# A change to a kernel

A Trainium2 kernel in Tile for eight cores. Each change is traced through the code before it is run; then its result is given, and at the end why.

## The inputs

From the reference program:

~~~python
D_MODEL = 1024
BATCH = 1
SEQ = 512
DEPTH = 2
SB_HEADS = 8
SB_HEAD_DIM = 64
SB_WIDTH = SB_HEADS * SB_HEAD_DIM
DIFF_HEADS = 4
DIFF_QK_DIM = 64
DIFF_V_DIM = 2 * DIFF_QK_DIM
DIFF_QK_WIDTH = DIFF_HEADS * 2 * DIFF_QK_DIM
DIFF_V_WIDTH = DIFF_HEADS * DIFF_V_DIM
ROPE_THETA = 500000.0
ROT_DIM = DIFF_QK_DIM // 4
Q_BLOCK = 128
IN_COLS = 3 * SB_WIDTH + 2 * DIFF_QK_WIDTH + DIFF_V_WIDTH + 2 * D_MODEL
PEER_HEADS = 8
PEER_N_KEYS = 128
PEER_N_EXPERTS = PEER_N_KEYS * PEER_N_KEYS
PEER_TOPK = 16
PEER_QUERY_DIM = 256
PEER_HALF_DIM = PEER_QUERY_DIM // 2
PEER_CHUNK = 128
NORM_EPS = 1e-6
kernel_name = "hybrid_sb_diffattn_peer_adaln"
_drawn_inputs = setup_float32
def setup_float32(seed: int = 0) -> dict:
    key = jax.random.key(0)
    ks = jax.random.split(key, 20)
    f32 = jnp.float32
    D = D_MODEL
    nrm = lambda k, shape, s: jax.random.normal(k, shape, f32) * s
    return {
        "x": nrm(ks[0], (BATCH, SEQ, D), 1.0),
        "c": nrm(ks[1], (BATCH, D), 1.0),
        "norm1_g": 1.0 + nrm(ks[2], (DEPTH, D), 0.02),
        "norm2_g": 1.0 + nrm(ks[3], (DEPTH, D), 0.02),
        "ada_w": nrm(ks[4], (DEPTH, D, 6 * D), 0.5 * D ** -0.5),
        "ada_b": nrm(ks[5], (DEPTH, 6 * D), 0.02),
        "w_in": nrm(ks[6], (DEPTH, D, IN_COLS), D ** -0.5),
        "gate_b": nrm(ks[7], (DEPTH, 2 * D), 0.02),
        "diff_lambda": nrm(ks[8], (DEPTH, 4, DIFF_QK_DIM), 0.1),
        "diff_subln_g": 1.0 + nrm(ks[9], (DEPTH, DIFF_V_DIM), 0.02),
        "w_branch_sb": nrm(ks[10], (DEPTH, SB_WIDTH, D), SB_WIDTH ** -0.5),
        "w_branch_diff": nrm(ks[11], (DEPTH, DIFF_V_WIDTH, D), DIFF_V_WIDTH ** -0.5),
        "w_out": nrm(ks[12], (DEPTH, D, D), D ** -0.5),
        "peer_wq": nrm(ks[13], (DEPTH, D, PEER_HEADS * PEER_QUERY_DIM), D ** -0.5),
        "peer_subkeys": nrm(ks[14], (DEPTH, PEER_HEADS, 2, PEER_N_KEYS, PEER_HALF_DIM), PEER_HALF_DIM ** -0.5),
        "peer_u": nrm(ks[15], (DEPTH, PEER_N_EXPERTS, D), D ** -0.5),
        "peer_v": nrm(ks[16], (DEPTH, PEER_N_EXPERTS, D), 1.0),
        "final_g": 1.0 + nrm(ks[17], (D,), 0.02),
    }
def setup_float32(seed=0):
    import zlib
    import numpy as np
    out = dict(_drawn_inputs(seed))
    spreads = {}
    factors = {'gate_b': 4.031, 'diff_subln_g': 3.279, 'final_g': 2.872}
    for name, (base, spread) in spreads.items():
        noise = np.random.default_rng([zlib.crc32(name.encode()), seed]).standard_normal(out[name].shape)
        drawn = base * np.exp(spread * noise) if base else spread * noise
        out[name] = __import__('jax').numpy.asarray(drawn.astype(out[name].dtype))
    for name, factor in factors.items():
        out[name] = (out[name] * factor).astype(out[name].dtype)
    return out
def setup_inputs():
    return {k: jnp.asarray(v).astype(jnp.bfloat16) for k, v in setup_float32(0).items()}
~~~

## The kernel

This version passes the check below. Parts that the changes do not touch are left out, as marked.

~~~python
import math
import numpy as np
import ml_dtypes
import concourse.bass as bass
from concourse import mybir
from concourse.kernels.custom_comms.mesh import tile_mesh_allgather_device, tile_mesh_alltoall_device
F32 = mybir.dt.float32
BF = mybir.dt.bfloat16
FH = mybir.dt.float16
I32 = mybir.dt.int32
ACT = mybir.ActivationFunctionType
ALU = mybir.AluOpType
AX = mybir.AxisListType
GROUPS = [list(range(8))]
EIGHT = ("core_a", "core_b", "hbm")
EPS = 1e-6
NEG = -1e30
def input_shard_spec():
    return {
        "x": (None, EIGHT, None),
        "c": (None, EIGHT),
        "ada_w": (None, EIGHT, None),
        "peer_wq": (None, None, EIGHT),
        "peer_subkeys": (None, EIGHT, None, None, None),
        "peer_u": (None, EIGHT, None),
        "peer_v": (None, EIGHT, None),
    }
# ... lines 28 to 43 left out
    sel = np.zeros((2, 128, 64))
# ... lines 45 to 60 left out
    code = [16 * a + b for a, b in pairs]
    assert len(code) == 54
    ii = np.broadcast_to(np.concatenate([np.arange(128), np.array(code), np.zeros(10)]).astype(np.int32)[None, :],
                         (128, 192)).copy()
    iox = np.broadcast_to(np.repeat(np.arange(128), 16)[None, :], (128, 2048)).astype(np.float16).copy()
    return cb, sel.astype(bf), cs, ii, iox
def kernel(tc, ins, outs):
# ... lines 68 to 70 left out
    sel_d = nc.inline_tensor(sel_np, name="c_sel")
    cs_d = nc.inline_tensor(cs_np, name="c_cs")
    ii_d = nc.inline_tensor(ii_np, name="c_ii")
    iox_d = nc.inline_tensor(iox_np, name="c_iox")
    pid = nc.sync.partition_id()
# ... lines 76 to 81 left out
    ):
        def ps(name, shape=(128, 512), dtype=F32, tag="ps"):
            return pp.tile(list(shape), dtype, name=name, tag=tag, bufs={"ps": 4, "pa": 2, "pg": 2}[tag])
        def after(later, earlier):
            tc.add_manual_dep(later.ins, earlier.ins.name,
                              mybir.DependencyInfo(mybir.DependencyClass.Sync, mybir.DependencyReason.DATA),
                              reason="bulk load behind exchange")
        def order(later, earlier):
            if earlier is not None:
                tc.add_manual_dep(later.ins, earlier.ins.name,
                                  mybir.DependencyInfo(mybir.DependencyClass.NoSync, mybir.DependencyReason.DATA),
                                  reason="program order")
        turn = [0]
        def stream():
            turn[0] += 1
            return f"s{turn[0] % 3}"
        def allgather(out, in_):
            tile_mesh_allgather_device(tc, out, in_, "R p f -> S p R f", replica_groups=GROUPS, stream=stream())
        def alltoall(out, in_):
            tile_mesh_alltoall_device(tc, out, in_, replica_groups=GROUPS, stream=stream())
        hist, flight = [], []
        def bulk(out, in_, gate=None, window=2.5):
            d = nc.sync.dma_start(out=out, in_=in_)
            if gate is not None:
                after(d, gate)
            if hist:
                order(d, hist[-1])
            hist.append(d)
            flight.append(2.0 * math.prod(out.shape) / 3.3e5 * (2 if out.shape[-1] < 256 else 1))
            ahead, j = 0.0, len(hist) - 2
            while j >= 0 and ahead + flight[j] < window:
                ahead += flight[j]
                j -= 1
            if j >= 0:
                after(d, hist[j])
            return d
        mms = []
        def pe(r):
            if mms:
                order(r, mms[-1])
            mms.append(r)
            return r
        def mm(*a, **k):
            return pe(nc.tensor.matmul(*a, **k))
        def transpose(*a):
            return pe(nc.tensor.transpose(*a))
        awA = ap.tile([128, 2048], BF, name="awA", tag="c0")
        nc.scalar.dma_start(out=awA[:], in_=ins["ada_w"][0, :, 0:2048])
        nc.scalar.preload_act_table_set("natural_log_exp_and_others")
        ccol = cp.tile([128, 1], BF, name="ccol")
        nc.sync.dma_start(out=ccol[:], in_=ins["c"][:, :].rearrange("o p -> p o"))
        cb = cp.tile([128, 10, 128], BF, name="cb")
        rows = cp.tile([32, 128], BF, name="rows")
        rows1 = cp.tile([16, 128], BF, name="rows1")
        xrow = tp.tile([64, 1024], BF, name="xrow", tag="f2k", bufs=4)
        nc.sync.dma_start(out=xrow[:], in_=ins["x"][0, :, :])
        nc.sync.dma_start(out=cb[:, 0:2, :], in_=cb_d[:, 0:256].rearrange("p (a b) -> p a b", a=2))
        arow = tp.tile([96, 128], BF, name="arow", bufs=1)
# ... lines 140 to 143 left out
        def add_rows(key, ap_):
            nonlocal off
            n = ap_.shape[0]
            bulk(rows[off:off + n, :], ap_)
            prow[key] = 16 + off
            off += n
        ident, ones, nones, negtri, keep_sb, mask_sb, mask_df, iota, swap, ones128 = (cb[:, k, :] for k in range(10))
        epsc = cp.tile([128, 1], F32, name="epsc")
        nc.vector.memset(epsc[:], EPS)
        onec = cp.tile([128, 1], F32, name="onec")
        nc.vector.memset(onec[:], 1.0)
        cact = cp.tile([128, 1], FH, name="cact")
        ce = tp.tile([128, 1], F32, name="ce")
# ... lines 157 to 162 left out
        sixty = cp.tile([128, 1], F32, name="sixty")
        nc.vector.memset(sixty[:], 60.0)
        cols = cp.tile([128, 64], F32, name="cols")
        def col(key, k=0, n=1):
            o = prow[key] + k
            return cols[:, o:o + n]
        modv = [cp.tile([128, 48], F32, name=f"modv{l}") for l in range(2)]
        adab = cp.tile([128, 96], F32, name="adab")
        gsh = {}
        mloc_op = []
        def ada_mm(l, t0, chunks):
            ps_m = ps("ps_m")
            t = 0
            for aw in chunks:
                for j in range(aw.shape[1] // 128):
                    mm(ps_m[:, t:t + 1], aw[:, j * 128:(j + 1) * 128], cact[:], start=True, stop=True)
                    t += 1
            mloc = cp.tile([128, t], F32, name=f"mloc{l}{t0}")
            mloc_op.append(nc.vector.tensor_copy(mloc[:], ps_m[:, 0:t]))
            mg = tp.tile([128, 8, t], F32, name="mpart", tag="f2k", bufs=4)
            allgather(mg[:], mloc[:])
            return l, t0, t, mg
        def ada_sum(l, t0, t, mg, behind=None):
            parts = [(l, t0, 0, t)] if t <= 48 else [(l, t0, 0, 48), (0, 40, 48, t)]
            for l_, t0, a, b in parts:
                n_ = t0 + b - a
                o = modv[l_][:, t0:n_]
                order(nc.vector.tensor_reduce(o, mg[:, :, a:b].rearrange("p r t -> p t r"), AX.X, ALU.add), behind)
                nc.vector.tensor_tensor(o, o, adab[:, 48 * l_ + t0:48 * l_ + n_], ALU.add)
        def mod(l, which):
            return modv[l][:, which * 8:(which + 1) * 8]
        def mod_gs(l, n):
            g_ = cp.tile([128, 8], F32, name=f"gs{l}{n}")
            r_ = nc.vector.scalar_tensor_tensor(g_[:], mod(l, 1 + 3 * n), 1.0, col(f"n{n + 1}", 8 * l, 8), ALU.add, ALU.mult)
            gsh[l, n] = g_[:], mod(l, 3 * n)
            return r_
# ... lines 199 to 202 left out
        xT = cp.tile([128, 8, 64], F32, name="xT", tag="xres", bufs=3)
        sqx = tp.tile([128, 8, 64], BF, name="sqx", tag="f1k", bufs=2)
# ... lines 205 to 211 left out
        def row_consts():
            ps_q = ps("ps_rowb", (128, 8, 128), BF)
            transpose(ps_q[:, 0, 0:off], rows[0:off, :], ident[0:off, 0:off])
            nc.scalar.activation(cols[:, 16:16 + off], ps_q[:, 0, 0:off], ACT.Copy)
        gbrow = tp.tile([4, 128], BF, name="gbrow", bufs=1)
        gbc = cp.tile([128, 4], F32, name="gbc")
        def load_gb(gate):
            for l in range(2):
                bulk(gbrow[2 * l:2 * l + 2, :], ins["gate_b"][l, :].rearrange("(b c) -> b c", b=2)[:, bass.ds(pid * 128, 128)], gate)
        def gb_consts():
            pgb = ps("ps_gb", (128, 8, 128), BF)
            transpose(pgb[:, 0, 0:4], gbrow[:], ident[0:4, 0:4])
            nc.vector.tensor_scalar(gbc[:], pgb[:, 0, 0:4], 60.0, None, ALU.add)
        identh = cp.tile([128, 128], FH, name="identh")
        W = {}
        def load_w1(l, gate=None, part=8):
            w1 = wp.tile([128, 8, 704], BF, name="w1")
            wi = ins["w_in"][l, :, :]
            pieces = [(pid * 64 + 1536, 128, 64), (pid * 64 + 2048, 192, 64), (pid * 64, 0, 64), (pid * 64 + 512, 64, 64),
                      (pid * 64 + 1024, 512, 64), ((pid // 2) * 128 + 2560, 576, 128),
                      (pid * 128 + 3072, 256, 128), (pid * 128 + 4096, 384, 128)]
            for j, (so, do, n) in enumerate(pieces):
                if j == part:
                    W["w1g", l] = (w1, wi, pieces[4:])
                    break
                bulk(w1[:, :, do:do + n], wi[:, bass.ds(so, n)].rearrange("(k p) c -> p k c", p=128), gate)
            W["w1", l] = w1
        def load_q(l, gate=None):
            wq = wp.tile([128, 8, 256], BF, name="wq")
            skr = tp.tile([128, 2, 128], BF, name="skr")
            for a in range(2):
                bulk(wq[:, 4 * a:4 * a + 4, :], ins["peer_wq"][l, 512 * a:512 * a + 512, :].rearrange("(k p) c -> p k c", p=128), gate)
            bulk(skr[:], ins["peer_subkeys"][l, 0, :, :, :].rearrange("c n d -> n c d"), gate)
            W["wq", l] = wq
            W["skr", l] = skr
        def load_post(l, gate):
            wbs = wp.tile([64, 8, 1024], BF, name="wbs", tag="wA")
            wbd = wp.tile([128, 4, 1024], BF, name="wbd", tag="c0")
            wo = wp.tile([128, 8, 1024], BF, name="wo", tag="wB")
            if l == 0:
                W["lp"] = tp.tile([128, 2, 4, 64], BF, name="lp", tag="f1k", bufs=2)
                bulk(W["lp"][:], ins["diff_lambda"][:, :, :].flatten().unsqueeze(0).broadcast_to([128, 512])
                     .rearrange("p (l a d) -> p l a d", l=2, a=4), gate, 4.0)
            for a in range(2):
                bulk(wbs[:, 4 * a:4 * a + 4, :], ins["w_branch_sb"][l, 256 * a:256 * a + 256, :]
                     .rearrange("(h p) c -> p h c", p=64), gate, 4.0)
            for a in range(2):
                bulk(wbd[:, 2 * a:2 * a + 2, :], ins["w_branch_diff"][l, 256 * a:256 * a + 256, :]
                     .rearrange("(h p) c -> p h c", p=128), gate, 4.0)
            if l == 0:
                W["awB"] = awB = ap.tile([128, 3072], BF, name="awB", tag="c1")
                for a in range(3):
                    bulk(awB[:, 1024 * a:1024 * a + 1024], ins["ada_w"][0, :, 2048 + 1024 * a:3072 + 1024 * a], window=4.0)
            W["post", l] = wbs, wbd, wo
            load_wo(l, range(2))
            if l == 1:
                load_wo(1, range(2, 4))
        def load_wo(l, pieces, gate=None):
            for a in pieces:
                bulk(W["post", l][2][:, 2 * a:2 * a + 2, :], ins["w_out"][l, 256 * a:256 * a + 256, :]
                     .rearrange("(h p) c -> p h c", p=128), gate)
        def load_v(l, gate):
            vs = [wp.tile([128, 8, 1024], BF, name="vA", tag="wA"), wp.tile([128, 8, 1024], BF, name="vB", tag="wB")]
            for a in range(8):
                bulk(vs[a // 4][:, 2 * (a % 4):2 * (a % 4) + 2, :],
                     ins["peer_v"][l, 256 * a:256 * a + 256, :].rearrange("(i p) d -> p i d", p=128), gate)
            W["v", l] = vs
        def load_u(l, idx, gate=None):
            for i in idx:
                us = wp.tile([128, 1024], BF, name=f"u{i}")
                bulk(us[:], ins["peer_u"][l, i * 128:(i + 1) * 128, :], gate)
                W.setdefault(("u", l), []).append(us)
        def u_tr(l, idx, engs="avavvavav", behind=None, tags=("pa", "pg", "pa", "ps", "ps", "ps", "pg", "pa", "pg")):
            for n_, i in enumerate(idx):
                us = W["u", l][i]
                pu = ps("ps_u", (128, 8, 128), BF, tag=tags[n_ % len(tags)])
                for k in range(8):
                    transpose(pu[:, k, :], us[:, k * 128:(k + 1) * 128], ident)
                if engs[n_ % len(engs)] == "a":
                    nc.scalar.activation(us[:], pu[:].rearrange("p k e -> p (k e)"), ACT.Copy)
                else:
                    order(nc.vector.tensor_copy(us[:], pu[:].rearrange("p k e -> p (k e)")), behind)
        def u_pre(l, i):
            us = W["u", l][i]
            pu = ps("ps_u", (128, 8, 128), BF, tag="pg")
            for k in range(8):
                transpose(pu[:, k, :], us[:, k * 128:(k + 1) * 128], ident)
            return lambda behind: order(nc.scalar.activation(us[:], pu[:].rearrange("p k e -> p (k e)"), ACT.Copy), behind)
        cs = cp.tile([128, 2, 512], FH, name="cs")
        bulk(cb[:, 2:10, :], cb_d[:, 256:1280].rearrange("p (a b) -> p a b", a=8))
        bulk(cs[:], cs_d[:, :].rearrange("p (a b) -> p a b", a=2))
        load_w1(0, mloc_op[0], 4)
        nlam = cp.tile([128, 2], F32, name="nlam")
        subg = cp.tile([128, 2], F32, name="subg")
        ii = cp.tile([128, 192], I32, name="ii")
        sel = cp.tile([128, 64], BF, name="sel")
        iox = cp.tile([128, 128, 16], FH, name="iox")
        def late_consts():
            bulk(ii[:], ii_d[:, :])
            bulk(sel[:], sel_d[bass.ds(pid % 2, 1), :, :].rearrange("o p t -> (o p) t"))
        def lam_consts(lp):
            lpp = tp.tile([128, 2, 2, 64], F32, name="lpp", tag="f2k", bufs=4)
            lps = cp.tile([128, 2, 2], F32, name="lps")
            for l in range(2):
                nc.vector.tensor_tensor(lpp[:, l], lp[:, l, 0::2, :], lp[:, l, 1::2, :], ALU.mult)
            nc.vector.tensor_reduce(lps[:], lpp[:], AX.X, ALU.add)
            nc.scalar.activation(lps[:], lps[:], ACT.Exp)
            for l in range(2):
                li = 0.8 - 0.6 * math.exp(-0.3 * l)
                nc.vector.scalar_tensor_tensor(nlam[:, l:l + 1], lps[:, l, 1:2], -li, lps[:, l, 0:1], ALU.add, ALU.subtract)
                nc.vector.tensor_scalar(subg[:, l:l + 1], col("sub", l), 1.0 - li, None, ALU.mult)
        def rms_scale(src, out):
            nc.scalar.activation(out, src, ACT.Ln, bias=epsc[:])
            return nc.scalar.activation(out, out, ACT.Exp, scale=-0.5)
        def new_H(name):
            return ap.tile([128, 2, 8, 8, 32], FH, name=f"H{name}", tag="H")
        def send_H(H, h, hb):
            allgather(H[:, h].rearrange("p r k t -> p r (k t)"), hb[:].rearrange("p k t -> p (k t)"))
        def finish_norm(l, n, h, xg, rs, H, behind=None):
            hb = tp.tile([128, 8, 32], FH, name="hb", bufs=2)
            order(nc.vector.tensor_tensor(xg, xg, rs.unsqueeze(1).broadcast_to([128, 8, 32]), ALU.mult), behind)
            r_ = nc.vector.tensor_tensor(hb[:], xg, gsh[l, n][1].unsqueeze(2).broadcast_to([128, 8, 32]), ALU.add)
            send_H(H, h, hb)
            return r_
# ... lines 336 to 340 left out
        rs = tp.tile([128, 64], F32, name="rs1", bufs=1)
# ... lines 342 to 345 left out
        xn = tp.tile([128, 8, 64], F32, name="xnf", tag="f2k", bufs=4)
        hb_op = None
        for h in range(2):
            hs = slice(32 * h, 32 * h + 32)
            r_ = (nc.gpsimd if h else nc.vector).tensor_tensor(xn[:, :, hs], xT[:, :, hs], rs[:, hs].unsqueeze(1).broadcast_to([128, 8, 32]), ALU.mult)
            if h == 0:
                order(r_, gs_op)
            hb = tp.tile([128, 8, 32], FH, name="hb", bufs=2)
            order(nc.vector.tensor_tensor(xn[:, :, hs], xn[:, :, hs], gs.unsqueeze(2).broadcast_to([128, 8, 32]), ALU.mult), hb_op)
            hb_op = nc.vector.tensor_tensor(hb[:], xn[:, :, hs], sh.unsqueeze(2).broadcast_to([128, 8, 32]), ALU.add)
            send_H(H1, h, hb)
        order(nc.vector.tensor_copy(identh[:], ident), hb_op)
        w1_, wi_, pieces_ = W["w1g", 0]
        for so, do, n in pieces_[0:2]:
            bulk(w1_[:, :, do:do + n], wi_[:, bass.ds(so, n)].rearrange("(k p) c -> p k c", p=128), hb_op)
        add_rows("n2", ins["norm2_g"][:, :].rearrange("l (k p) -> (l k) p", p=128))
        add_rows("fg", ins["final_g"][:].rearrange("(k p) -> k p", p=128))
        add_rows("sub", ins["diff_subln_g"][:, :])
        def warm_up(n):
            warm = ps("ps_warm")
            for k in range(n):
                mm(warm[:, 0:256], ident, cb[:, 0:2, :].rearrange("p a b -> p (a b)"), start=True, stop=True)
        def halves(p_, w_, c0, H):
            out_ = []
            for h in range(2):
                for k in range(8):
                    out_.append(mm(p_[:].rearrange("p (r h t) -> p h r t", r=8, h=2)[:, h], w_[:, k, c0:c0 + 128],
                                   H[:, h, :, k, :], start=(k == 0), stop=(k == 7)))
            return out_
        warm_up(24)
        for l in range(2):
            w1 = W["w1", l]
            def proj(name, c0, ks=range(8), p_=None, tag="ps"):
                p_ = p_ or ps(name, tag=tag)
                for k in ks:
                    mm(p_[:].rearrange("p (r h t) -> p h r t", r=8, h=2), w1[:, k, c0:c0 + 128],
                       H1[:, :, :, k, :], start=(k == 0), stop=(k == 7))
                return p_
            arena = ap.tile([128, 8192], FH, name="arena", tag="bigA")
            Hall = ap.tile([128, 4, 8, 2, 2, 32], FH, name="Hall", tag="b0")
            arena2 = ap.tile([128, 2048], FH, name="arena2", tag="b1")
# ... lines 387 to 390 left out
            def at(p, n):
                nonlocal aoff
                v_ = arena[0:p, aoff:aoff + n]
                aoff += n
                return v_
            pqk = ps("ps_dqk")
            first = halves(pqk, w1, 128, H1)
            qkb = tp.tile([128, 512], FH, name="qkb", tag="f1k", bufs=2)
            nc.scalar.activation(qkb[:], pqk[:], ACT.Copy)
            pqk = proj("ps_sqk", 0)
            sq_ = at(64, 512)
            sk_ = at(64, 512)
            sb_op = None
            for hs in (slice(256, 512), slice(0, 256)):
                sb_op = nc.vector.tensor_scalar(sq_[:, hs], pqk[0:64, hs], 0.125, None, ALU.mult)
                nc.scalar.activation(sk_[:, hs], pqk[64:128, hs], ACT.Copy)
            for m in range(4):
                for r in range(2):
                    nc.gpsimd.tensor_copy(
                        Hall[:, m, :, r, :, :].rearrange("p k h t -> p h k t"), H1[:, :, 2 * m + r, :, :])
            if l == 0:
                for so, do, n in pieces_[2:]:
                    bulk(w1_[:, :, do:do + n], wi_[:, bass.ds(so, n)].rearrange("(k p) c -> p k c", p=128), first[0])
                load_gb(first[0])
            load_post(l, first[0])
            psw = ps("ps_sw")
            mm(psw[:], swap, qkb[:], start=True, stop=True)
            t1 = tp.tile([128, 512], F32, name="t1", tag="f2k", bufs=4)
            t2 = tp.tile([128, 512], F32, name="t2", tag="f2k", bufs=4)
# ... lines 420 to 426 left out
            def vproj(m):
                p_ = ps("ps_v")
                for k in range(8):
                    mm(p_[:, 0:192], Hall[:, m, k].rearrange("p r h t -> p (r h t)"), w1[:, k, 512:704],
                       start=(k == 0), stop=(k == 7))
                nc.vector.tensor_copy(vv[:, m, :], p_[:, 0:192])
            vproj(0)
            sps = [None] * 4
            for grp in ((3, 2), (1,), (0,)):
# ... lines 436 to 441 left out
                ab = tp.tile([128, 512], F32, name="ab", tag="f2k", bufs=4)
                if grp == (0,):
                    nc.vector.tensor_scalar(ab[:, 0:o_], z[:, 0:o_], 60.0, None, ALU.min)
                else:
                    nc.scalar.activation(ab[:, 0:o_], z[:, 0:o_], ACT.Abs)
                nc.scalar.activation(ab[:, 0:o_], ab[:, 0:o_], ACT.Exp, scale=1.0 if grp == (0,) else -1.0)
                nc.scalar.activation(ab[:, 0:o_], ab[:, 0:o_], ACT.Ln, bias=onec[:])
                spg = at(128, o_)
                if grp == (0,):
                    nc.vector.tensor_tensor(spg, z[:, 0:o_], ab[:, 0:o_], ALU.max)
                else:
                    nc.vector.scalar_tensor_tensor(spg, z[:, 0:o_], 0.0, ab[:, 0:o_], ALU.max, ALU.add)
                o_ = 0
# ... lines 455 to 462 left out
            for qt in range(4):
                n = 128 * (qt + 1)
                s_ = ps("ps_s", tag="ps" if qt >= 2 else "pa")
                mm(s_[:, 0:n], dq[:, qt * 128:n], dk[:, 0:n], start=True, stop=False)
                mm(s_[:, qt * 128:n], ident, mask_df, start=False, stop=True)
                mx = tp.tile([128, 4], F32, name="mx", bufs=4)
                nc.vector.tensor_reduce(mx[:, 0:1], s_[:, 0:n], AX.X, ALU.min)
                p_ = at(128, n) if qt < 3 else tp.tile([128, 512], FH, name="pexp", bufs=1)
# ... lines 471 to 474 left out
                if qt == 1:
# ... lines 476 to 479 left out
                    def gate_pre(b, p_, behind=None):
                        ge = tp.tile([128, 512], F32, name="ge", tag="f2k", bufs=4)
                        r_ = nc.scalar.activation(ge[:], p_[:], ACT.Relu, bias=gbc[:, 2 * l + b:2 * l + b + 1])
                        order(r_, behind)
                        ges.append(ge)
                        return r_
                    grecv = ap.tile([128, 2, 8, 64], FH, name="grecv")
                    def gate_act(b, behind):
                        ge = ges[b]
                        order(nc.scalar.activation(ge[:], ge[:], ACT.Exp, scale=-1.0, bias=sixty[:]), behind)
                        nc.scalar.activation(ge[:], ge[:], ACT.Ln, bias=onec[:])
                    def gate_fin(b, behind=None):
                        order(nc.scalar.activation(gsend[:, b], ges[b][:].rearrange("p (r t) -> p r t", r=8), ACT.Exp, scale=-1.0), behind)
                    def gate_send(b):
                        alltoall(grecv[:, b], gsend[:, b])
# ... lines 495 to 499 left out
            def sbw(grp):
                a = ps("ps_a")
                o_ = 0
                for k in grp:
                    n = 512 - 128 * k
                    a_ = a[:, o_:o_ + n]
                    o_ += n
                    mm(a_, sk_[:, k * 128:(k + 1) * 128], sq_[:, k * 128:512], start=(k == grp[0]), stop=False)
                    mm(a_, negtri, sps[k], start=False, stop=False)
                    for k2 in range(k + 1, 4):
# ... lines 510 to 520 left out
            def ptr(qt):
                pt_ = ps("ps_pt", (128, 8, 128), FH, tag="pg")
                for k in range(qt + 1):
                    transpose(pt_[:, k, :], pes[qt][:, k * 128:(k + 1) * 128], identh[:])
                nc.vector.tensor_copy(pT[:, 0:qt + 1, qt * 128:qt * 128 + 128], pt_[:, 0:qt + 1, :])
# ... lines 526 to 536 left out
            ysb = ps("ps_ysb")
            yd = ps("ps_yd")
            for k in range(4):
                mm(yd[:, k * 128:512], vv[:, k, 64:192], pT[:, k, k * 128:512], start=(k == 0), stop=(k == 3))
            for k in range(4):
                mm(ysb[0:64, k * 128:512], vv[:, k, 0:64], wws[k], start=(k == 0), stop=(k == 3))
            gate_act(0, pe_op)
            gate_fin(0)
            nc.vector.tensor_copy(ysd, yd[:].rearrange("p (r t) -> p r t", r=8))
            yss_op = nc.scalar.activation(yss[0:64], ysb[0:64, :].rearrange("p (r t) -> p r t", r=8), ACT.Copy)
            if l == 0:
                load_wo(0, range(2, 4), yss_op)
                late_consts()
                load_q(0)
                load_u(0, range(9))
            yrd = ap.tile([128, 8, 64], FH, name="yrd")
            alltoall(yrd[:], ysd)
            yrs = ap.tile([64, 8, 64], FH, name="yrs")
            alltoall(yrs[:], yss[0:64])
            gate_send(0)
            gate_pre(1, proj("ps_g", 384, range(4, 8), pg1))
            gate_act(1, yss_op)
            if l == 0:
                adaB = ada_mm(0, 16, [W["awB"][:]])
            wbs, wbd, wo = W["post", l]
            ydc = tp.tile([128, 4, 64], F32, name="ydc", tag="f1k", bufs=2)
            nc.vector.scalar_tensor_tensor(ydc[:], yrd[:, 1::2, :], nlam[:, l:l + 1], yrd[:, 0::2, :], ALU.mult, ALU.add)
            ysq = tp.tile([128, 4, 64], BF, name="ysq", bufs=1)
            ydq_op = nc.vector.tensor_tensor(ysq[:], ydc[:], ydc[:], ALU.mult)
            psa = ps("ps_ba", (128, 8, 64))
            def sb_branch(ms):
                for m in ms:
                    for r in range(8):
                        mm(psa[:, m, :], wbs[:, r, m * 128:(m + 1) * 128], yrs[:, r, :], start=(r == 0), stop=(r == 7))
# ... lines 571 to 575 left out
            rsd = tp.tile([128, 256], F32, name="rsd", tag="f2k", bufs=4)
            if l == 0:
                gate_fin(1)
                rms_scale(pn[:, 0:256], rsd[:])
            else:
                gate_fin(1, rms_scale(pn[:, 0:256], rsd[:]))
            gate_send(1)
            ydn = tp.tile([128, 4, 64], FH, name="ydn", bufs=1)
            ydn_op = nc.vector.scalar_tensor_tensor(ydn[:].rearrange("p a b -> p (a b)"), ydc[:].rearrange("p a b -> p (a b)"),
                                                    subg[:, l:l + 1], rsd[:], ALU.mult, ALU.mult)
            mga = tp.tile([128, 8, 64], FH, name="mga", tag="f2k", bufs=4)
            mgb = tp.tile([128, 8, 64], FH, name="mgb", tag="f2k", bufs=4)
            mg = tp.tile([128, 8, 64], FH, name="mg", tag="f1k", bufs=2)
# ... lines 589 to 600 left out
            if l == 0:
                ada_sum(*adaB, behind=mg_op)
                mod_gs(0, 1)
            x1 = cp.tile([128, 8, 64], F32, name=f"x1_{l}", tag="xres", bufs=3)
            H2 = new_H(f"b{l}")
            sq = tp.tile([128, 8, 64], BF, name="sq1", tag="f1k", bufs=2)
            xg = tp.tile([128, 8, 64], F32, name="xg1", tag="f2k", bufs=4)
            skr = W["skr", l]
            warm_up(4)
            for m0, nm in ((0, 4), (4, 3), (7, 1)):
                psy = ps("ps_y", (128, 4, 64))
                for m in range(nm):
                    for k in range(8):
                        mm(psy[:, m, :], wo[:, k, (m0 + m) * 128:(m0 + m + 1) * 128], mg[:, k, :],
                           start=(k == 0), stop=(k == 7))
                xs = x1[:, m0:m0 + nm, :]
                for m in range(nm):
                    nc.vector.scalar_tensor_tensor(xs[:, m], psy[:, m], mod(l, 2)[:, m0 + m:m0 + m + 1],
                                                   xcur[:, m0 + m, :], ALU.mult, ALU.add)
                if nm == 1:
                    nc.vector.tensor_tensor(sq[:, m0:m0 + nm], xs, xs, ALU.mult)
                else:
                    nc.scalar.activation(sq[:, m0:m0 + nm], xs, ACT.Square)
                nc.gpsimd.tensor_tensor(xg[:, m0:m0 + nm], xs, gsh[l, 1][0][:, m0:m0 + nm].unsqueeze(2).broadcast_to([128, nm, 64]), ALU.mult)
            u_evac = u_pre(l, 9 * l)
            ps_sk = ps("ps_sk", (128, 2, 512), BF)
            for c in range(2):
                transpose(ps_sk[:, c, 0:128], skr[:, c, :], ident)
            skT = wp.tile([128, 2, 128], BF, name="skT")
            nc.scalar.activation(skT[:], ps_sk[:, :, 0:128], ACT.Copy)
            pn = ps("ps_n")
            for k in range(8):
                mm(pn[:, 0:64], ones, sq[:, k, :], start=(k == 0), stop=(k == 7))
            rs = tp.tile([128, 64], F32, name="rs1", bufs=1)
            u_evac(rms_scale(pn[:, 0:64], rs[:]))
            hb_op = None
            for h in range(2):
                hs = slice(32 * h, 32 * h + 32)
                hb_op = finish_norm(l, 1, h, xg[:, :, hs], rs[:, hs], H2, hb_op)
            if l == 0:
                u_tr(0, range(1, 9), behind=hb_op)
            else:
                u_tr(1, range(10, 16), behind=hb_op)
                warm_up(2)
            wq = W["wq", l]
            qfirst = []
            S_itx = ap.tile([128, 2, 1024], I32, name="S", tag="c1")
            S = S_itx[:, 0].rearrange("p (m c n) -> p m c n", m=4, c=2)
            itx = S_itx[:, 1].bitcast(FH).rearrange("p (c m a b) -> p c m a b", c=2, m=4, a=16)
            qTs = []
            for c in range(2):
                pq = ps("ps_q")
                if c == 0:
                    qfirst = halves(pq, wq, 0, H2)
                else:
                    for k in range(8):
                        mm(pq[:].rearrange("p (r h t) -> p h r t", r=8, h=2), wq[:, k, 128:256],
                           H2[:, :, :, k, :], start=(k == 0), stop=(k == 7))
                qT = tp.tile([128, 512], FH, name="qT", tag="f2k", bufs=4)
                nc.scalar.activation(qT[:], pq[:], ACT.Copy)
                qTs.append(qT)
            def scores(c):
                pS = ps("ps_S", (128, 4, 128))
                for m in range(4):
                    mm(pS[:, m, :], qTs[c][:, m * 128:(m + 1) * 128], skT[:, c, :], start=True, stop=True)
                nc.vector.scalar_tensor_tensor(S[:, :, c, :], pS[:].bitcast(I32), -128,
                                               ii[:, 0:128].unsqueeze(1).broadcast_to([128, 4, 128]),
                                               ALU.bitwise_and, ALU.bitwise_or)
            actT = ap.tile([128, 2, 16, 256], FH, name="actT", tag="bigA")
            glast = [None]
            def gemm1(i, hook=None):
                pa = ps("ps_a1", tag=("pa", "ps", "ps")[i % 3])
                for k in range(8):
                    mm(pa[:].rearrange("p (h r t) -> p h r t", h=2, r=8), W["u", l][i][:, k * 128:(k + 1) * 128],
                       H2[:, :, :, k, :], start=(k == 0), stop=(k == 7))
                    if k == 2 and hook:
                        hook()
                glast[0] = nc.scalar.activation(actT[:, :, i, :], pa[:].rearrange("p (h n) -> p h n", h=2), ACT.Gelu)
            scores(0)
            gemm1(0, lambda: scores(1))
            if l == 0:
                load_u(0, range(9, 16), qfirst[0])
                bulk(iox[:], iox_d[:, :].rearrange("p (a b) -> p a b", a=128), qfirst[0])
                aw1 = []
                for a in range(2):
                    t_ = ap.tile([128, 3072 + 1024 * a], BF, name=f"awC{a}", tag=f"b{a}")
                    for b in range(2):
                        bulk(t_[:, 1536 * b:1536 * b + 1536], ins["ada_w"][1, :, 3072 * a + 1536 * b:3072 * a + 1536 * b + 1536], qfirst[0])
                    aw1.append(t_)
                bulk(t_[:, 3072:4096], ins["ada_w"][0, :, 5120:6144], qfirst[0])
            load_v(l, qfirst[0])
            vs = W["v", l]
            T = tp.tile([128, 4, 2, 16], F32, name="T", bufs=1)
            for m in range(4):
                for c in range(2):
                    sv = S[:, m, c, :].bitcast(F32)
                    nc.vector.max(T[:, m, c, 0:8], sv)
                    s2 = tp.tile([128, 128], F32, name="s2")
                    nc.vector.match_replace(s2[:], T[:, m, c, 0:8], sv, -3e38)
                    nc.vector.max(T[:, m, c, 8:16], s2[:])
            itop = tp.tile([128, 4, 2, 16], I32, name="itop", bufs=1)
# ... lines 702 to 704 left out
            cand = tp.tile([128, 4, 54], F32, name="cand", bufs=1)
# ... lines 706 to 711 left out
            nc.vector.scalar_tensor_tensor(cand[:].bitcast(I32), cand[:].bitcast(I32), -256,
                                           ii[:, 128:182].unsqueeze(1).broadcast_to([128, 4, 54]),
                                           ALU.bitwise_and, ALU.bitwise_or)
            B = tp.tile([128, 4, 16], F32, name="B", bufs=1)
            for m in range(4):
                nc.vector.max(B[:, m, 0:8], cand[:, m, :])
                c2 = tp.tile([128, 54], F32, name="c2")
                nc.vector.match_replace(c2[:], B[:, m, 0:8], cand[:, m, :], -3e38)
                nc.vector.max(B[:, m, 8:16], c2[:])
            ge_ = tp.tile([128, 4, 16], F32, name="ge_", bufs=1)
            gsm = tp.tile([128, 4], F32, name="gsm", bufs=1)
# ... lines 723 to 726 left out
            rsnd = tp.tile([128, 4, 2, 3, 16], FH, name="rsnd", bufs=1)
            res = tp.tile([128, 3, 4, 16], FH, name="res", bufs=1)
            nc.vector.tensor_tensor(res[:, 0], ge_[:], gsm[:].unsqueeze(2).broadcast_to([128, 4, 16]), ALU.mult)
            kk = tp.tile([128, 2, 4, 16], I32, name="kk", bufs=1)
            nc.vector.tensor_scalar(kk[:, 0], B[:].bitcast(I32), 255, 4, ALU.bitwise_and, ALU.logical_shift_right)
            nc.vector.tensor_scalar(kk[:, 1], B[:].bitcast(I32), 15, None, ALU.bitwise_and)
            kf = tp.tile([128, 2, 4, 16], FH, name="kf", bufs=1)
            nc.vector.tensor_copy(kf[:], kk[:])
            eq = ap.tile([128, 8, 16, 16], FH, name="eq", tag="c0")
# ... lines 736 to 743 left out
            rrec = tp.tile([128, 8, 3, 16], FH, name="rrec", bufs=1)
            alltoall(rrec[:].rearrange("p r a b -> p r (a b)"),
                                      rsnd[:].rearrange("p m d a b -> p (m d) (a b)"))
            ent = tp.tile([128, 3, 64], FH, name="ent", bufs=1)
            def entries():
                pe_ = ps("ps_e", (128, 8, 64))
                rc2 = tp.tile([128, 3, 128], FH, name="rc2", bufs=1)
                nc.vector.tensor_copy(rc2[:].rearrange("p a (r b) -> p a r b", r=8), rrec[:].rearrange("p r a b -> p a r b"))
                for a in range(3):
                    mm(pe_[:, a, :], rc2[:, a, :], sel[:], start=True, stop=True)
                nc.vector.tensor_copy(ent[:], pe_[:, 0:3, :])
            G = [None, None]
            GR = [None, None]
            AB = {}
            def onehots(tc_):
                A_ = tp.tile([128, 128, 16], FH, name="Aoh", tag="f4k", bufs=4)
                B_ = tp.tile([128, 128, 16], FH, name="Boh", tag="f4k", bufs=4)
                e_ = [ent[:, a, 16 * tc_:16 * tc_ + 16].unsqueeze(1).broadcast_to([128, 128, 16]) for a in range(3)]
                nc.vector.tensor_tensor(B_[:], iox[:], e_[2], ALU.is_equal)
                nc.vector.tensor_tensor(A_[:], iox[:], e_[1], ALU.is_equal)
                nc.vector.tensor_tensor(A_[:], A_[:], e_[0], ALU.mult)
                AB[tc_] = A_, B_
            def gates(tc_, t4s):
                A_, B_ = AB[tc_]
                hf = tc_ // 2
                if G[hf] is None:
                    G[hf] = ap.tile([128, 128, 32], FH, name=f"G{hf}", tag=f"b{hf}")
                    GR[hf] = ap.tile([128, 8, 16, 32], FH, name=f"GR{hf}", tag=f"c{hf}")
                for t4 in t4s:
                    pg = ps("ps_G", (128, 4, 128), tag="pa" if tc_ == 3 and t4 == 0 else "pg")
                    for tt in range(4):
                        mm(pg[:, tt, :], B_[:, :, 4 * t4 + tt], A_[:, :, 4 * t4 + tt], start=True, stop=True)
                    t0 = 16 * (tc_ % 2) + 4 * t4
                    nc.scalar.activation(G[hf][:, :, t0:t0 + 4].rearrange("p i t -> p t i"), pg[:], ACT.Copy)
                if tc_ % 2 == 1 and t4s[-1] == 3:
                    alltoall(GR[hf][:].rearrange("p r i t -> p r (i t)"),
                                              G[hf][:].rearrange("p (r i) t -> p r (i t)", r=8))
            ent_mm = []
            def do_entries():
                entries()
                if l == 0:
                    load_w1(1, mms[-1])
                    load_q(1, mms[-1])
                for t_ in range(4):
                    onehots(t_)
            plan = {7: do_entries, 10: lambda: gates(0, (0, 1)), 11: lambda: gates(0, (2, 3)), 12: lambda: gates(1, (0, 1)),
                    13: lambda: gates(1, (2, 3)), 14: lambda: gates(2, (0, 1)), 15: lambda: gates(2, (2, 3))}
            for i in range(1, 16):
                gemm1(i)
                if l == 0 and 2 <= i <= 8:
                    u_tr(0, [i + 7], "a", tags=("pg",))
                if l == 0 and i == 4:
                    adaC = ada_mm(1, 0, [t_[:] for t_ in aw1])
                if i in plan:
                    plan[i]()
            order(nc.scalar.preload_act_table_set("natural_log_exp_and_others"), glast[0])
            x2 = cp.tile([128, 8, 64], F32, name=f"x2_{l}", tag="xres", bufs=3)
            if l == 0:
                ada_sum(*adaC)
                for n in range(2):
                    mod_gs(1, n)
            def mult(hf):
                r_ = None
                for g in range(4):
                    av = actT[:, hf, 4 * g:4 * g + 4, :].rearrange("p i (r t) -> p i r t", r=8)
                    r_ = nc.vector.tensor_tensor(av, av, GR[hf][:, :, 4 * g:4 * g + 4, :].rearrange("p r i t -> p i r t"), ALU.mult)
                return r_
            parts = ((0, 32), (32, 32)) if l == 0 else ((0, 32), (32, 16), (48, 16))
            osend, orecv, pz = {}, {}, {}
            def xslice(tiles, p, c0, nd):
                t0, n = parts[p]
                b_ = 64 * (t0 % 32) + 8 * n * c0
                return tiles[t0 // 32][:, b_:b_ + 8 * n * nd]
            def gemm2(p, d, c0, nd):
                t0, n = parts[p]
                hf = t0 // 32
                if hf not in osend:
                    osend[hf] = ap.tile([128, 2048], BF, name=f"os{hf}", tag=f"b{hf}")
                    orecv[hf] = ap.tile([128, 2048], BF, name=f"or{hf}", tag=f"c{hf}")
                po_ = ps("ps_o")
                for i in range(16):
# ... lines 825 to 827 left out
                    mm(po_[:, 0:8 * n], vs[i // 8][:, i % 8, d * 128:(d + 1) * 128], av, start=(i == 0), stop=(i == 15))
                dv = xslice(osend, p, c0, nd).rearrange("p (r d t) -> p r d t", r=8, d=nd)[:, :, d - c0, :]
                src = po_[:, 0:8 * n].rearrange("p (r t) -> p r t", r=8)
                if p == 0 and d % 2 == 1:
                    order(nc.vector.tensor_copy(dv, src), mult1 if d == 7 else None)
                else:
                    nc.scalar.activation(dv, src, ACT.Copy)
            def send(p, c0, nd):
                alltoall(*(xslice(t_, p, c0, nd).rearrange("p (r c) -> p r c", r=8) for t_ in (orecv, osend)))
            tot = [None]
            squares = {}
            def total(p, c0, nd):
                t0, n = parts[p]
                rv = xslice(orecv, p, c0, nd).rearrange("p (r c) -> p r c", r=8)
                hs = slice(t0, t0 + n)
                xs = x2[:, c0:c0 + nd, hs]
                if nd >= 4:
                    order(nc.vector.tensor_reduce(xs, rv.rearrange("p r (d t) -> p d t r", d=nd), AX.X, ALU.add), tot[0])
                    nc.vector.tensor_tensor(xs, xs, mod(l, 5)[:, c0:c0 + nd].unsqueeze(2).broadcast_to([128, nd, n]), ALU.mult)
                    tot[0] = nc.vector.tensor_tensor(xs, xs, x1[:, c0:c0 + nd, hs], ALU.add)
                else:
                    if p not in pz:
                        pz[p] = ps("ps_sum", (128, 8, n), tag="pa")
                    src = pz[p][:, c0:c0 + nd, :]
                    for r in range(8):
                        mm(src, ident, rv[:, r, :], start=(r == 0), stop=(r == 7))
                    for j in range(nd):
                        order(nc.vector.scalar_tensor_tensor(xs[:, j], src[:, j], mod(l, 5)[:, c0 + j:c0 + j + 1],
                                                             x1[:, c0 + j, hs], ALU.mult, ALU.add), tot[0])
                if p not in nrm:
                    nrm[p] = (tp.tile([128, 8, 32], BF, name="sq", bufs=2) if l == 0 else
                              sq4[:, 32 * t0:32 * (t0 + n)].rearrange("p (k q t) -> p k q t", k=8, q=4),
                              tp.tile([128, 8, 32], F32, name="xg", bufs=2))
                sq_, xg_ = nrm[p]
                g_ = (col("fg", 0, 8) if l == 1 else gsh[1, 0][0])[:, c0:c0 + nd].unsqueeze(2).broadcast_to([128, nd, n])
                if l == 0:
                    tot[0] = nc.vector.tensor_tensor(sq_[:, c0:c0 + nd], xs, xs, ALU.mult)
                    nc.gpsimd.tensor_tensor(xg_[:, c0:c0 + nd], xs, g_, ALU.mult)
                else:
                    xb = xs.unsqueeze(2).broadcast_to([128, nd, 4, n])
                    if nd >= 4:
                        squares[p] = lambda: nc.scalar.activation(sq_[:, c0:c0 + nd], xb, ACT.Square)
                    else:
                        tot[0] = nc.vector.tensor_tensor(sq_[:, c0:c0 + nd], xb, xb, ALU.mult)
                    nc.gpsimd.tensor_tensor(xgt(xg_, n).rearrange("p j q t -> p q j t")[:, c0 // 2:(c0 + nd) // 2],
                                            xs.rearrange("p (q j) t -> p q j t", j=2), g_.rearrange("p (q j) t -> p q j t", j=2), ALU.mult)
            def xgt(xg_, n):
                return xg_[:].rearrange("p a b -> p (a b)")[:, 0:8 * n].rearrange("p (j q t) -> p j q t", j=2, q=4)
            nrm = {}
            if l == 1:
                tailb = wp.tile([128, 2560], BF, name="tailb", tag="w1")
                identf = tailb[:, 0:256].bitcast(F32)
                sq4 = tailb[:, 512:2560]
                nc.vector.tensor_copy(identf, ident)
            def half_rstd(hf):
                pn = ps("ps_n")
                for k in range(8):
                    mm(pn[:, 0:32], ones, nrm[hf][0][:, k, :], start=(k == 0), stop=(k == 7))
                rst = tp.tile([128, 32], F32, name="rs")
                rms_scale(pn[:, 0:32], rst[:])
                return rst[:]
            def next_half(hf):
                return finish_norm(1, 0, hf, nrm[hf][1][:], half_rstd(hf), Hn)
            def final_out(p):
# ... lines 892 to 897 left out
                for j in range(2):
                    transpose(pf[0:m_, j, :], xgt(nrm[p][1], n)[:, j].rearrange("p q t -> p (q t)"), identf)
                rst = tp.tile([128, 1], F32, name="rsf")
                nc.scalar.activation(rst[0:m_], pn[0:m_, 0:1], ACT.Ln, bias=epsc[0:m_])
                nc.scalar.activation(rst[0:m_], rst[0:m_], ACT.Exp, scale=-0.5)
                fo = tp.tile([128, 256], BF, name="fo", tag="hb", bufs=2)
                nc.vector.tensor_scalar(fo[0:m_], pf[0:m_].rearrange("p j d -> p (j d)"), rst[0:m_], None, ALU.mult)
                fall = ap.tile([128, 8, 256], BF, name=f"fall{p}", tag=("H", "c0", "b0")[p])
                ov = outs[0][0, :, :].rearrange("(r t) d -> t r d", r=8)[t0:t0 + n]
                pieces = 2 if p == 2 else 1
                for a in range(pieces):
                    w_ = m_ // pieces
                    allgather(fall[w_ * a:w_ * a + w_], fo[w_ * a:w_ * a + w_])
                for q in range(4):
                    (nc.sync, nc.scalar)[q % 2].dma_start(out=ov[:, :, 256 * q:256 * q + 256], in_=fall[n * q:n * q + n])
            mult1 = None
            mlast = mult(0)
            if l == 0:
                load_u(1, range(16), mlast)
            Hn = None
            for d in range(8):
                if d == 6:
                    mult1 = mult(1)
                if d < 2:
                    gates(3, ((0, 1), (2, 3))[d])
                gemm2(0, d, 0, 8)
            send(0, 0, 8)
            if l == 0:
                for d in range(8):
                    gemm2(1, d, *((0, 4) if d < 4 else (4, 2) if d < 6 else (6, 2)))
                    if d == 2:
                        total(0, 0, 8)
# ... lines 930 to 939 left out
                total(1, 4, 2)
                u_tr(1, range(0, 2), "a", tags=("pg", "ps"))
                total(1, 6, 2)
                hb_op = next_half(1)
                u_tr(1, range(2, 9), "av", behind=hb_op, tags=("pg", "ps"))
                H1 = Hn
            else:
                for d in range(8):
                    gemm2(1, d, 0, 8)
# ... lines 949 to 951 left out
                for d in range(8):
                    gemm2(2, d, *((0, 4) if d < 4 else (4, 2) if d < 6 else (6, 2)))
                    if d == 3:
                        send(2, 0, 4)
                        squares[0]()
                    if d == 5:
                        send(2, 4, 2)
# ... lines 959 to 962 left out
                total(2, 0, 4)
                squares[1]()
                squares[2]()
                total(2, 4, 2)
                final_out(1)
# ... lines 968 to 971 left out
~~~

## The check

Each version is built for the chip and then run in the instruction-level simulator with its race detector on. The run must end, and the outputs must be finite and agree with the reference within bounds. A version can fail by a data race, a semaphore race, a deadlock, NaN or inf, wrong values, a read of memory that it has not written, or a refusal by the build. The simulator fills memory that was never written with NaN and refuses most reads of bytes that still belong to an earlier tile. Tile gives a tile its slot at its first write; tiles of one tag take their slots in the order in which the code first writes them, while other ready work may be reordered; a deadlock over slots is found when the kernel is built.

## Change 1, to the kernel above

~~~diff
--- before.py
+++ after.py
@@ -306,9 +306,9 @@
         ii = cp.tile([128, 192], I32, name="ii")
         sel = cp.tile([128, 64], BF, name="sel")
         iox = cp.tile([128, 128, 16], FH, name="iox")
-        def late_consts():
-            bulk(ii[:], ii_d[:, :])
-            bulk(sel[:], sel_d[bass.ds(pid % 2, 1), :, :].rearrange("o p t -> (o p) t"))
+        def late_consts(gate):
+            bulk(ii[:], ii_d[:, :], gate)
+            bulk(sel[:], sel_d[bass.ds(pid % 2, 1), :, :].rearrange("o p t -> (o p) t"), gate)
         def lam_consts(lp):
             lpp = tp.tile([128, 2, 2, 64], F32, name="lpp", tag="f2k", bufs=4)
             lps = cp.tile([128, 2, 2], F32, name="lps")
@@ -546,9 +546,8 @@
             yss_op = nc.scalar.activation(yss[0:64], ysb[0:64, :].rearrange("p (r t) -> p r t", r=8), ACT.Copy)
             if l == 0:
                 load_wo(0, range(2, 4), yss_op)
-                late_consts()
                 load_q(0)
-                load_u(0, range(9))
+                load_u(0, range(8))
             yrd = ap.tile([128, 8, 64], FH, name="yrd")
             alltoall(yrd[:], ysd)
             yrs = ap.tile([64, 8, 64], FH, name="yrs")
@@ -638,7 +637,7 @@
                 hs = slice(32 * h, 32 * h + 32)
                 hb_op = finish_norm(l, 1, h, xg[:, :, hs], rs[:, hs], H2, hb_op)
             if l == 0:
-                u_tr(0, range(1, 9), behind=hb_op)
+                u_tr(0, range(1, 8), behind=hb_op)
             else:
                 u_tr(1, range(10, 16), behind=hb_op)
                 warm_up(2)
@@ -679,7 +678,8 @@
             scores(0)
             gemm1(0, lambda: scores(1))
             if l == 0:
-                load_u(0, range(9, 16), qfirst[0])
+                late_consts(qfirst[0])
+                load_u(0, range(8, 16), qfirst[0])
                 bulk(iox[:], iox_d[:, :].rearrange("p (a b) -> p a b", a=128), qfirst[0])
                 aw1 = []
                 for a in range(2):
@@ -790,7 +790,7 @@
                     13: lambda: gates(1, (2, 3)), 14: lambda: gates(2, (0, 1)), 15: lambda: gates(2, (2, 3))}
             for i in range(1, 16):
                 gemm1(i)
-                if l == 0 and 2 <= i <= 8:
+                if l == 0 and 1 <= i <= 8:
                     u_tr(0, [i + 7], "a", tags=("pg",))
                 if l == 0 and i == 4:
                     adaC = ada_mm(1, 0, [t_[:] for t_ in aw1])
@@ -865,12 +865,17 @@
                     nc.gpsimd.tensor_tensor(xg_[:, c0:c0 + nd], xs, g_, ALU.mult)
                 else:
                     xb = xs.unsqueeze(2).broadcast_to([128, nd, 4, n])
+                    def gain():
+                        nc.gpsimd.tensor_tensor(xgt(xg_, n).rearrange("p j q t -> p q j t")[:, c0 // 2:(c0 + nd) // 2],
+                                                xs.rearrange("p (q j) t -> p q j t", j=2), g_.rearrange("p (q j) t -> p q j t", j=2), ALU.mult)
                     if nd >= 4:
-                        squares[p] = lambda: nc.scalar.activation(sq_[:, c0:c0 + nd], xb, ACT.Square)
+                        def late():
+                            nc.scalar.activation(sq_[:, c0:c0 + nd], xb, ACT.Square)
+                            gain()
+                        squares[p] = late
                     else:
                         tot[0] = nc.vector.tensor_tensor(sq_[:, c0:c0 + nd], xb, xb, ALU.mult)
-                    nc.gpsimd.tensor_tensor(xgt(xg_, n).rearrange("p j q t -> p q j t")[:, c0 // 2:(c0 + nd) // 2],
-                                            xs.rearrange("p (q j) t -> p q j t", j=2), g_.rearrange("p (q j) t -> p q j t", j=2), ALU.mult)
+                        gain()
             def xgt(xg_, n):
                 return xg_[:].rearrange("p a b -> p (a b)")[:, 0:8 * n].rearrange("p (j q t) -> p j q t", j=2, q=4)
             nrm = {}
@@ -909,7 +914,7 @@
                     w_ = m_ // pieces
                     allgather(fall[w_ * a:w_ * a + w_], fo[w_ * a:w_ * a + w_])
                 for q in range(4):
-                    (nc.sync, nc.scalar)[q % 2].dma_start(out=ov[:, :, 256 * q:256 * q + 256], in_=fall[n * q:n * q + n])
+                    (nc.sync, nc.scalar if p == 2 else nc.sync)[q % 2].dma_start(out=ov[:, :, 256 * q:256 * q + 256], in_=fall[n * q:n * q + n])
             mult1 = None
             mlast = mult(0)
             if l == 0:
~~~

### Trace

**1. The hunks, in order.**
- `late_consts(gate)`: the two bulk loads of `ii` (int32 [128,192]) and `sel` (bf16 [128,64]) gain a gate operand.
- Attention tail at `l == 0`: the call `late_consts()` goes, and `load_u(0, range(9))` becomes `range(8)`.
- `u_tr(0, range(1, 9), ...)` becomes `range(1, 8)`.
- After `gemm1(0, ...)`: `late_consts(qfirst[0])` is added, and `load_u(0, range(9, 16))` becomes `range(8, 16)`.
- Expert loop: `2 <= i <= 8` becomes `1 <= i <= 8`, with `u_tr(0, [i + 7], "a", tags=("pg",))`.
- `total` at `l == 1`: the gpsimd multiply into `xg_` becomes `gain()`, deferred into `squares[p]` when `nd >= 4`.
- `final_out`: the output stores of parts 0 and 1 all go to the sync queue.

**2. Gates of `late_consts`.** `bulk` takes `gate` as its third positional argument and calls `after(d, gate)`. `qfirst[0]` is the first matmul that `halves(pq, wq, 0, H2)` returned, issued before the call. That matmul reads `wq` and `H2` and does not depend on `ii`, so the gate edge itself closes no cycle. `load_q` and `load_u(0, range(8))` now follow `load_wo` in `hist` directly. `order(d, hist[-1])` always points backwards, so nothing there waits on a later load.

**3. Who reads `sel`.** `entries()` reads `sel[:]` in `mm(pe_[:, a, :], rc2[:, a, :], sel[:], ...)`. It is reached through `do_entries`, which is `plan[7]` inside `for i in range(1, 16)`. The load now precedes that loop in the code, so the write comes before the read and Tile orders the two. This one closes.

**4. Who reads `ii`.** The printed readers are two. The first is in `scores(c)`: `nc.vector.scalar_tensor_tensor(S[:, :, c, :], pS[:].bitcast(I32), -128, ii[:, 0:128]...broadcast_to([128, 4, 128]), ALU.bitwise_and, ALU.bitwise_or)`. The second is the candidate step, reading `ii[:, 128:182]`.

The candidate step stands after the new call, since it follows `load_v` and the `T` loop. It is ordered behind the load.

For `scores`, the lines in the new code stand in this order:
`scores(0)`
`gemm1(0, lambda: scores(1))`
`if l == 0:`
`    late_consts(qfirst[0])`

Question: does either call of `scores` run only after `late_consts`? At `l = 0`, `scores(0)` is called straight away and traces its VectorE instruction there. `gemm1(0, hook)` runs `for k in range(8)` and calls `hook()` at `k == 2`, so `scores(1)` is also traced inside that call. Both reads of `ii[:, 0:128]` are therefore traced before `bulk(ii[:], ii_d[:, :], gate)` exists.

**5. Is there an earlier writer of `ii`?** `ii = cp.tile([128, 192], I32, name="ii")` only makes the tile. The one printed writer is the bulk in `late_consts`, which was called in the attention tail before the change and whose call there is now removed. That removal is the wait that is lost: the read-after-write edge from the `ii` DMA to the two score instructions. A separate constant `iota` is a slice of `cb` and holds other bytes. Several constant-setup lines are left out before `ii` is created, and those cannot write a tile not yet made. Left-out lines after its creation show no sign of another load, and the printed `late_consts` loads the whole of it.

**6. What Tile makes of the reversed order.** Dependencies follow the traced order of accesses. The read comes first and the DMA second, so the edge is write-after-read: the DMA that fills `ii` waits for `scores(0)` and `scores(1)`, not the other way round. Could the schedule still put the DMA first? That edge forbids it. On every schedule the scores of layer 0 therefore read `ii` before any byte of it has been written. The tile has no slot by a first write at that moment, so either the build objects at that read or the simulator meets unwritten bytes, filled with NaN. The `bitwise_or` would merge those into the key codes. The race detector sees ordered accesses, so a data race is not the natural form. A wait cycle is not seen either: the DMA follows the matmul and the reads, and the reads need only `pS`.

**7. Layer 1.** At `l = 1` `late_consts` is not called again, and `ii` then holds its constants. The damage lies in layer 0 and comes first.

**8. The `u` tiles.** `load_u(0, range(8))` appends indices 0 to 7 to `W["u", 0]`, and the later call appends 8 to 15, so list index equals expert block. `u_pre(0, 0)` handles 0 and `u_tr(0, range(1, 8))` handles 1 to 7. The loop at i = 1 handles 8, at i = 4 handles 11 and at i = 8 handles 15. `gemm1(8)` reads block 8 at i = 8, seven trips after its transpose, and `gemm1(15)` reads block 15 after trip 8. Each is transposed exactly once. One extra `ps_u` tile of tag `pg` at i = 1 rotates through two slots; the first `gates` use of `pg` is at i = 10. The i = 1 transposes read the `u8` tile and so wait for the `u8` load, which is gated on `qfirst[0]`, an earlier matmul. No cycle.

**9. `gain` and `late`.** Both are local to one call of `total`, so `c0`, `nd`, `n`, `xs`, `g_` and `xg_` keep that call's values. `squares[1]()` precedes the printed `final_out(1)`, and `squares[2]()` precedes `total(2, 4, 2)`, whose own `gain()` runs at once. `squares[0]()` runs at d = 3. The call of `final_out(0)` is on left-out lines, so its place relative to that is not shown. Tag `xg` has two slots and its first writes now fall in the order of the `squares` calls 0, 1, 2, the same order as the tiles. The operands are SBUF ones: `xs` is from `x2`, `g_` from `cols`, `xg_` from `tp`. The Trainium skill's PSUM page bars GpSimd from PSUM, and none of these is there.

**10. Output stores.** `nc.scalar if p == 2 else nc.sync` picks sync for parts 0 and 1. Sync and scalar both issue plain SBUF to DRAM copies, and the four `ov` column ranges are disjoint. It closes.

**11. Weighing.** The fault that counts is the moved load: `ii` is read by `scores(0)` and `scores(1)` in layer 0 ahead of its only write, on every schedule. The other hunks trace clean where printed. The forecast is a read of memory never written; a refusal by the build at that read is the lesser possibility.

Verdict before the run: it reads memory that it has not written, or goes out of bounds (chance of passing: 3 in 100).

### Result

The version read memory that it had not written, or went out of bounds.

~~~text
concourse.bass_interp.WorkerFailure: Worker process crashed during simulation: 1 (exit code 1), 2 (exit code 1), 3 (exit code 1), 4 (exit code 1), 5 (exit code 1), 6 (exit code 1), 7 (exit code 1), 8 (exit code 1)
Worker 1 raised RuntimeError: Attempt to read data for sbuf tensor ii_200 (id: 33) accessed memory that's uninitialized
(The other workers' errors are in this exception's `raised`, and on stderr.)
~~~

## Trying a fix

Step 4 of the trace found this fault: `ii_200` is the tile `ii`, read at layer 0 by `scores(0)` and by `scores(1)` inside `gemm1(0, ...)` before `late_consts(qfirst[0])` is traced. Eight workers exited with code 1; the message shows Worker 1's error alone. The gated call belongs ahead of `scores(0)`.

~~~diff
--- before.py
+++ after.py
@@ -676,8 +676,9 @@
                         hook()
                 glast[0] = nc.scalar.activation(actT[:, :, i, :], pa[:].rearrange("p (h n) -> p h n", h=2), ACT.Gelu)
+            if l == 0:
+                late_consts(qfirst[0])
             scores(0)
             gemm1(0, lambda: scores(1))
             if l == 0:
-                late_consts(qfirst[0])
                 load_u(0, range(8, 16), qfirst[0])
                 bulk(iox[:], iox_d[:, :].rearrange("p (a b) -> p a b", a=128), qfirst[0])
~~~

The two score reads and the candidate read now follow the write of `ii`, so Tile makes them wait for it. The gate `qfirst[0]` is set by `halves` before the new place and needs neither constant, so no cycle forms. The order in `hist` stays the same. What remains is a fault hidden until now, chiefly in the deferred `gain()` and its three `xg` tiles over two slots, whose release by `final_out(0)` is on left-out lines. Chance of passing: 88 in 100.

The patched version passed the check.

The run confirms that tracing `late_consts(qfirst[0])` before `scores(0)` cures the fault; the patched version was not run on a chip. Both gates, the eight-block split of `load_u` and the deferred `gain()` stay. The score reads wait for the `ii` load again, as they did before the change, and that load now waits for `qfirst[0]`. The fault that the try named as remaining, in `gain()` and the `xg` tiles, rested on left-out lines for `final_out(0)`, and the run showed no such fault. No run tested the other hunks alone, and no printed line needs the same mend.

## Why change 1 failed

Tile derives dependencies from the order of the traced accesses. A read traced before a load makes the load wait for the read, and nothing makes the read wait for the load. Before the change, the call in the attention tail stood ahead of both `scores` calls and gave them that wait.

A chip would be harmed: `S[:, :, c, :]` takes index bits from `ii` by `bitwise_or`, so layer 0 would OR whatever bytes lay there into its keys (not run).

The trace in hindsight. Steps 4 and 5 decided it. Step 6's "The tile has no slot by a first write at that moment, so either the build objects" left two outcomes open; the result settles it: the build went through and the simulator refused the read. Step 9 left the place of `final_out(0)` to left-out lines, and the patched version's pass shows no deadlock over the `xg` slots. Step 5 leaned on left-out lines for there being no other load of `ii`, and the message, which finds it uninitialised at a read, supports that.

To carry over. When a change moves a load into a later call under Tile, list every reader of the loaded tile, including those run through a hook such as `lambda: scores(1)`, and check that the load still stands before the first of them in code order.
